# A change to a kernel

A Trainium2 kernel in raw Bass. Each change is traced through the code before it is run; then its result is given, and at the end why.

## The inputs

From the reference program:

~~~python
D_MODEL = 1024
BATCH = 1
SEQ = 512
DEPTH = 2
CTX_LEN = 256
GRID_W = 64
BLOCK = 128
WINDOW = 128
ROPE_BASE = 10000.0
EPS = 1e-6
N_MOD = 6
D_FF = 4 * D_MODEL
A_HEADS = 4
A_HEAD_DIM = D_MODEL // 8
A_WIDTH = A_HEADS * A_HEAD_DIM
A_GATES = 4 * A_HEADS
B_HEADS = 8
B_KV_HEADS = 2
B_HEAD_DIM = D_MODEL // 16
B_WIDTH = B_HEADS * B_HEAD_DIM
B_KV_WIDTH = B_KV_HEADS * B_HEAD_DIM
AB_IN = 4 * A_WIDTH + A_GATES + B_WIDTH + 2 * B_KV_WIDTH
AB_OUT = A_WIDTH + B_WIDTH
C_HEADS = 8
C_KV_HEADS = 2
C_HEAD_DIM = D_MODEL // 8
C_WIDTH = C_HEADS * C_HEAD_DIM
C_KV_WIDTH = C_KV_HEADS * C_HEAD_DIM
C_IN = C_WIDTH + 2 * C_KV_WIDTH
D_MIX = D_MODEL
HEAD_DIM = 64
A_WIDTH_2 = A_HEADS * HEAD_DIM
A_CHUNK = 128
B_DK = 64
B_DV = 64
B_WIDTH_2 = B_HEADS * B_DV
B_CONV = 4
B_CHUNK = 64
C_HEADS_2 = 4
C_DK = 32
C_DV = 64
C_KEY = C_HEADS_2 * C_DK
C_WIDTH_2 = C_HEADS_2 * C_DV
C_RANK = 16
C_TAU = 16.0
C_CHUNK = 64
D_FF_2 = 2816
ALPHA = (2.0 * DEPTH) ** 0.25
EPS_2 = 1e-5
def setup_inputs(seed=0):
    out = dict(first_inputs(seed))
    for name, value in second_inputs(seed + 1).items():
        if name != "x":
            out[name + "_2"] = value
    return out
def setup_inputs(seed=0):
    import zlib
    import numpy as np
    out = dict(_drawn_inputs(seed))
    spreads = {}
    factors = {'norm1_g': 3.129,
     'mlstm_norm_g': 8.0,
     'swa_q_norm_g': 8.0,
     'swa_k_norm_g': 8.0,
     'swa_sink': 8.0,
     'c_q_norm_g': 8.0,
     'c_k_norm_g': 8.0,
     'sgu_ln_g_2': 8.0,
     'sgu_ln_b_2': 57.543,
     'sgu_b_2': 3.502,
     'gdn_norm_g_2': 2.838,
     'gla_gate_b_2': 8.0,
     'gla_norm_g_2': 5.131}
    for name, (base, spread) in spreads.items():
        noise = np.random.default_rng([zlib.crc32(name.encode()), seed]).standard_normal(out[name].shape)
        drawn = base * np.exp(spread * noise) if base else spread * noise
        out[name] = __import__('jax').numpy.asarray(drawn.astype(out[name].dtype))
    for name, factor in factors.items():
        out[name] = (out[name] * factor).astype(out[name].dtype)
    return out
~~~

## The kernel

This version passes the check below. Parts that the changes do not touch are left out, as marked.

~~~python
from contextlib import ExitStack
import numpy as np
import concourse.bass as bass
from concourse import mybir
F32 = mybir.dt.float32
F32R = mybir.dt.float32r
ALU = mybir.AluOpType
ACT = mybir.ActivationFunctionType
AX = mybir.AxisListType.X
P = 128
D = 1024
KD = D // P
CTX = 256
SEQ = 512
TOK = CTX + SEQ
# ... lines 16 to 23 left out
ALL = [(0, 384), (384, 768)]
LAT = [(256, 768)]
# ... lines 26 to 28 left out
VECS = [("c", 8), ("c_ctx", 8), ("ada_b", 96), ("norm1_g", 16), ("norm2_g", 16), ("mlstm_g", 4),
# ... lines 30 to 32 left out
        ("gla_gb", 2), ("gla_g", 2), ("eps1", 1), ("eps2", 1), ("epsl", 1), ("one", 1)]
VOFF = {}
_o = 0
for _n, _w in VECS:
    VOFF[_n] = (_o, _w)
# ... lines 38 to 44 stand in the diff
def offsets(names):
    at, out = 0, {}
    for name, cols in names:
        out[name] = at
        at += cols
    return out, at
SHARED_AT, N_SHARED = offsets(SHARED)
FIRST_AT, N_FIRST = offsets(FIRST)
SECOND_AT, N_SECOND = offsets(SECOND)
def consts():
    r, c = np.arange(P)[:, None], np.arange(P)[None, :]
    a = {}
    a["ident"] = (r == c)
    a["ones"] = np.ones((P, P))
    a["blk64"] = (r // 64 == c // 64)
# ... lines 60 to 66 stand in the diff
    a["m_ge"] = (c >= r)
    for name, base, heads in (("self", 0, 4), ("selb", 32, 4), ("sel", 0, 8)):
        a[name] = np.concatenate([np.broadcast_to(r == base + h, (P, P)) for h in range(heads)], 1)
    a["selp"] = np.concatenate([(r == 2 * p + c // 64) for p in range(4)], 1)
    a["m_gla"] = (c >= r) & (c // 64 == r // 64)
    a["bd_gla"] = (r // 32 == np.arange(256)[None, :] // 64)
    t = np.arange(512)[None, :]
    a["rs128"] = np.broadcast_to(t % 128 != 0, (P, 512))
# ... lines 75 to 80 stand in the diff
    row, col = (t // 64).astype(np.float32), (t % 64).astype(np.float32)
    pairs = head_dim // 4
    inv = (np.float32(10000.0) ** (-np.arange(pairs, dtype=np.float32) / np.float32(pairs))).astype(np.float32)
    ang = np.concatenate([inv[:, None] * row[None], inv[:, None] * col[None]], 0)
    reps = P // ang.shape[0]
    return np.tile(np.cos(ang), (reps, 1)).astype(np.float32), np.tile(np.sin(ang), (reps, 1)).astype(np.float32)
def ftiles(w, cols, kt=KD):
    return [(w, k, c, P) for c in range(cols[0], cols[1], P) for k in range(kt)]
def down_tiles(w, rows):
    return [(w, k, c, P) for c in range(0, D, P) for k in range(rows[0], rows[1])]
def lead(w, cols, tiles):
    return ttiles(w, (cols[0], cols[0] + tiles * P)) + ftiles(w, (cols[0] + tiles * P, cols[1]))
# ... lines 93 to 102 left out
def ttiles(w, cols, kt=KD):
    return [(w, k, c, P) for k in range(kt) for c in range(cols[0], cols[1], P)]
# ... lines 105 to 107 left out
def stream():
    s = []
    for c in range(0, ADA_FIRST * P, 512):
        s += ttiles("ada0", (c, c + 512))
    s += lead("ab", (0, 1024), 3) + ftiles("ab", (1536, 2048)) + ftiles("ab", (2064, 2576)) + ftiles("ab", (2576, 2704))
# ... lines 113 to 119 stand in the diff
            if f is None:
                w = f"in{l}"
                s += lead(w, (0, 512), 4) + ftiles(w, (512, 2048)) + ftiles(w, (2048, 2560))
                s += ftiles(f"gates{l}", (0, P)) + ftiles(w, (2576, 2832)) + ftiles(w, (3088, 3344))
                s += ttiles(w, (2832, 3088)) + lead(f"out{l}", (0, D), 4)
# ... lines 125 to 130 left out
class Signal:
    def __init__(self, sem):
        self.sem = sem
        self.seen = {}
    def at(self, who, k):
        return self.seen.get(who, 0) + k + 1
    def advance(self, who, n):
        self.seen[who] = self.seen.get(who, 0) + n
    def next(self, who, step=1):
        self.seen[who] = self.seen.get(who, 0) + step
        return self.seen[who]
class Out:
    def __init__(self, bank, ready, who, freed, reuse):
        self.bank, self.ready, self.who, self.freed, self.reuse = bank, ready, who, freed, reuse
# ... lines 145 to 147 left out
        self.first = 0
# ... lines 149 to 155 left out
def program(nc, xT_d, vec_d, shared_d, first_d, second_d, gup_d, sguw_d, sgub_d, crow_d, ada_d, w_d, out_d):
    with ExitStack() as ctx:
        def sb(name, cols):
            return ctx.enter_context(nc.sbuf_tensor(name, [P, cols], F32))
        def signal(name):
            return Signal(ctx.enter_context(nc.semaphore(name)))
# ... lines 162 to 166 left out
        X, H = XH[:, 0:KD, :], XH[:, KD:2 * KD, :]
        H_r = nc.alloc_sbuf_tensor_at("H_r", [P, KD, TOK], F32R, offset=nc.sbuf_base - KD * TOK * 4)
        ring, ring_lo = with_rounded("ring", [P, RING, SLAB, P])
        ring_hi = ctx.enter_context(nc.sbuf_tensor("ring_hi", [P, RING, SLAB, P], F32R))
        ARENA = 24608
# ... lines 172 to 178 stand in the diff
        small = sb("small", 160)
        PS = ctx.enter_context(nc.psum_tensor("PS", [P, 8, 512], F32))
        def V(name, i=0, n=1):
            return vec[:, VOFF[name][0] + i:VOFF[name][0] + i + n]
        def C(name, i=0, n=P):
            if name in SHARED_AT:
                return con[:, SHARED_AT[name] + i:SHARED_AT[name] + i + n]
            at = FIRST_AT[name] if name in FIRST_AT else SECOND_AT[name]
            return con2[:, at + i:at + i + n]
        def area(at, *dims, of=arena):
            n = int(np.prod(dims))
            assert at + n <= ARENA, (at, n)
            a = of[:, at:at + n]
            if len(dims) == 2:
                return a.rearrange("p (a b) -> p a b", a=dims[0])
            if len(dims) == 3:
                return a.rearrange("p (a b c) -> p a b c", a=dims[0], b=dims[1])
            return a
        vec_loaded = signal("vectors_loaded")
        loaded = signal("inputs_loaded")
        rope_loaded = signal("rope_loaded")
# ... lines 200 to 207 left out
        evac = {"act": signal("evacuated_by_act"), "dve": signal("evacuated_by_dve")}
# ... lines 209 to 211 left out
        dve_step = signal("dve_step")
# ... lines 213 to 226 left out
        def a_link(act, ins):
            ins.then_inc(act_step.sem, 1)
            act.wait_ge(act_step.sem, act_step.next("act"))
        def v_link(dve, ins):
            ins.then_inc(dve_step.sem, 1)
            dve.wait_ge(dve_step.sem, dve_step.next("dve"))
        def end_stage(eng, who):
            eng.drain().then_inc(stage.sem, 1)
            eng.wait_ge(stage.sem, stage.next(who, 3))
# ... lines 236 to 259 left out
        def high_up_to(act, slab):
            while Splits.high < min(slab, N_SLABS):
                n = Splits.high
                act.wait_ge(slab_loaded[n % RING].sem, 16 * (n // RING + 1))
                nc.scalar.activation(ring_hi[:, n % RING, :, :], ring[:, n % RING, :, :], ACT.Copy).then_inc(hi_ready.sem, 1)
# ... lines 265 to 277 left out
        def first_mean_pe(pe):
            pe.wait_ge(part_sum.sem, part_sum.next("pe"))
            pe.matmul(PS[:, 1, :], C("ones"), scratch[:], start=True, stop=True).then_inc(first_mean.sem, 1)
        def row_sums_pe(pe, t):
            if t["sums"] == "mean":
# ... lines 283 to 288 left out
                pe.wait_ge(evac["dve"].sem, o.freed)
                pe.matmul(PS[:, 1, :], C("ones"), X[:, t["m"], lo:hi], start=False, stop=True).then_inc(sum_ready.sem, 1)
                pe.wait_ge(tile_sq.sem, tile_sq.next("pe", KD))
                pe.matmul(PS[:, 0, :], C("ones"), sq_buf(t, t["m"], lo, hi), start=False, stop=True).then_inc(sum_ready.sem, 1)
# ... lines 293 to 297 left out
            for i, (lo, hi) in enumerate(t["segs"]):
                pe.wait_ge(tile_sq.sem, tile_sq.at("pe", (KD - 1) * n + i))
                pe.matmul(PS[:, i, 0:hi - lo], C("ones"), sq_buf(t, t["m"], lo, hi), start=False, stop=True).then_inc(sum_ready.sem, 1)
            tile_acc.advance("pe", (KD - 2) * n)
            tile_sq.advance("pe", KD * n)
        def squares_act(act, t):
# ... lines 304 to 306 left out
            if t["sums"] == "mean":
                for k in range(KD - 2) if m == KD - 3 else range(m, m + 1) if m >= KD - 2 else ():
                    act.wait_ge(mean_used.sem, mean_used.next("act"))
                    buf = sq_buf(t, k, *t["segs"][0])
                    nc.scalar.activation(buf, buf, ACT.Square).then_inc(tile_sq.sem, 1)
                return
            for o, (lo, hi) in zip(t["outs"], t["segs"]):
                act.wait_ge(evac["dve"].sem, o.freed)
                nc.scalar.activation(sq_buf(t, m, lo, hi), X[:, m, lo:hi], ACT.Square).then_inc(tile_sq.sem, 1)
# ... lines 316 to 327 left out
        def sums_ahead_dve(dve, t):
# ... lines 329 to 333 left out
            if m == KD - 3:
# ... lines 335 to 337 left out
                nc.vector.tensor_scalar(mean[:], PS[:, 1, :], 2.0 / D, None, ALU.mult).then_inc(first_used.sem, 1)
# ... lines 339 to 343 left out
        def sums_dve(dve, t):
# ... lines 345 to 348 left out
            dve.wait_ge(evac["dve"].sem, o.freed)
# ... lines 350 to 364 left out
        def gemm_pe(pe, tiles):
            at = 0
            while at < len(tiles):
                unit = tiles[at:at + tiles[at].get("together", 1)]
                at += len(unit)
                for o in [o for t in unit for o in t["outs"]]:
                    if o.reuse:
# ... lines 372 to 377 stand in the diff
                        pe.wait_ge(unit[0]["input_ready"][0].sem, unit[0]["input_ready"][1][k])
                    for t in unit:
                        w_hi, w_lo, last_of_slab = split_tiles(pe, t["n"])
                        for o, (lo, hi) in zip(t["outs"], t["segs"]):
                            x_hi, x_lo = t["rhs"](k, lo, hi)
# ... lines 383 to 387 left out
                                    ins = pe.matmul(PS[:, o.bank, 0:t["n"] * P], x, w.rearrange("p a b -> p (a b)"), **flags)
                            if k == kt - 1:
                                ins.then_inc(mm_done.sem, 1)
                        if last_of_slab:
                            if k == kt - 1:
# ... lines 393 to 398 stand in the diff
            tiles[0]["together"] = n
            for t in tiles[:n]:
                t["last_slab"] = tiles[n - 1]["last_slab"]
            return tiles
        ada_loaded = [signal(f"ada_half_loaded{i}") for i in range(ADA_SLOTS)]
# ... lines 404 to 439 left out
        def gain(l, s, n):
# ... lines 441 to 448 left out
        def gemm_evac(eng, who, tiles):
            for i, t in enumerate(tiles + [dict(late=None), dict(late=None)]):
                if who == "act" and i >= 2 and tiles[i - 2]["late"]:
                    tiles[i - 2]["late"](eng)
                if i >= len(tiles):
                    continue
                if who == "act":
# ... lines 456 to 461 stand in the diff
                    split_up_to(eng, t["last_slab"] + 3)
                    for n in t.get("ada_sum", []):
# ... lines 464 to 469 stand in the diff
                    if o.who == who:
                        eng.wait_ge(mm_done.sem, o.ready)
                        width = hi - lo if t["mode"] == "F" else t["n"] * P
                        t["ev"](eng, PS[:, o.bank, 0:width], lo, hi).then_inc(evac[who].sem, 1)
# ... lines 474 to 477 left out
        banks = Banks()
# ... lines 479 to 483 left out
        def ftile(rhs, segs, who, ev, kt=KD, post=None, late=None):
            return dict(mode="F", n=1, kt=kt, segs=segs, rhs=rhs, ev=ev, post=post, late=late, outs=[banks.take(who) for _ in segs],
                        last_slab=planned(kt))
        def ttile(rhs, toks, n, who, ev):
            return dict(mode="T", n=n, kt=KD, segs=[(P * t, P * t + P) for t in toks], rhs=rhs, ev=ev, post=None, late=None,
                        outs=[banks.take(who) for _ in toks], last_slab=planned(KD * n))
        XHI = area(18464, KD, TOK, of=arena_r)
        XHI2 = area(20480, KD, SEQ, of=arena_r)
        def x_h(k, lo, hi):
# ... lines 493 to 512 left out
        def split_dve(src, second, segs):
            def fn(dve):
                for k in range(KD):
                    for lo, hi in segs:
                        split_input(dve, src, second, k, lo, hi)
                    split_ahead(dve, k, 3)
            return fn
        def copy_act(dst, scale=1.0):
# ... lines 521 to 526 stand in the diff
            return ev
        def copy_dve(dst):
            def ev(eng, ps, lo, hi):
                return nc.vector.tensor_copy(dst(lo, hi), ps)
            return ev
        def rows_dve_to(pieces, first):
            def ev(eng, ps, lo, hi):
                for dst, at, n in pieces:
                    ins = nc.vector.tensor_copy(dst[0:n, lo - first:hi - first], ps[at:at + n])
                return ins
# ... lines 537 to 558 left out
        def inverse_roots(act, segs, eps, centred):
# ... lines 560 to 564 left out
            def power(i):
                r = root(i)[:, 0:segs[i][1] - segs[i][0]]
                nc.scalar.activation(r, r, ACT.Exp, scale=-0.5).then_inc(std_ready.sem, 1)
# ... lines 568 to 581 left out
        def first_squares_act(act, segs):
            for k in range(KD):
                if k % 3 == 0:
                    fetch_slab(act, ACT_SLABS[k // 3])
                for lo, hi in segs:
                    nc.scalar.activation(tmp_sq[:, k, lo:hi], X[:, k, lo:hi], ACT.Square).then_inc(sq_ready.sem, 1)
            nc.scalar.activation(small[:, 159:160], V("one"), ACT.Ln)
        def first_sums_pe(pe, segs):
            for i, (lo, hi) in enumerate(segs):
                pe.wait_ge(first_acc.sem, first_acc.at("pe", (KD - 2) * len(segs) + i))
                pe.matmul(PS[:, i, 0:hi - lo], C("ones"), tmp_sq[:, 0, lo:hi], start=True, stop=True).then_inc(sum_ready.sem, 1)
# ... lines 593 to 647 left out
        def modulate(l, n):
            def affine(act, k, lo, hi):
                for s, a, b in streams(lo, hi):
                    ins = nc.scalar.activation(H[:, k, a:b], H[:, k, a:b], ACT.Identity,
                                               bias=mods[:, l, s, 24 * n + k:24 * n + k + 1], scale=amul[:, l, s, n, k:k + 1])
                return ins
            return affine
        def layer_norm_affine(name, l):
            def affine(act, k, lo, hi):
                return nc.scalar.activation(X[:, k, lo:hi], H[:, k, lo:hi], ACT.Identity, bias=V(name + "_b", 8 * l + k),
                                            scale=V(name + "_g", 8 * l + k))
# ... lines 659 to 662 left out
        def ada_act(act):
# ... lines 664 to 667 left out
            nc.scalar.activation(cs[:, :, 1], V("c_ctx", 0, 8), ACT.Silu).then_inc(silu_c.sem, 1)
# ... lines 669 to 672 left out
            for i in range(N_ADA):
                act.wait_ge(ada_out.sem, i + 1)
                nc.scalar.activation(ada_rows[0:2, 512 * i:512 * i + 512], PS[0:2, 2 + i, :], ACT.Copy).then_inc(ada_row.sem, 1)
        def later_loads(act):
# ... lines 677 to 679 left out
            act.dma_start(con2[:, 0:FIRST_AT["cos128"]], first_d[:, 0:FIRST_AT["cos128"]]).then_inc(first_loaded.sem, 16)
# ... lines 681 to 704 left out
        def ada_dve(dve):
# ... lines 706 to 709 left out
            dve.wait_ge(std_ready.sem, std_ready.next("dve", len(ALL)))
# ... lines 711 to 721 left out
        HSQ, HRS = 4, 8
        def head_norm(items, at):
            sq = [area(at + 512 * i, 512) for i in range(HSQ)]
# ... lines 725 to 728 left out
            def act_fn(act):
                for g in range(0, len(items), per):
                    group = range(g, min(g + per, len(items)))
                    for i in group:
                        if i >= HSQ:
                            act.wait_ge(hn_sum.sem, hn_sum.at("act", i - HSQ))
                        nc.scalar.activation(sq[i % HSQ][:, 0:width(items[i])], items[i][0], ACT.Square).then_inc(hn_sq.sem, 1)
                    for i in group:
                        act.wait_ge(hn_sum.sem, hn_sum.at("act", i))
                        if i >= HRS:
                            act.wait_ge(hn_done.sem, hn_done.at("act", i - HRS))
                        it = items[i]
                        ins = nc.scalar.activation(rs[i % HRS][:, 0:width(it)], PS[:, i % 8, 0:width(it)], ACT.Ln, bias=V(it[4]), scale=it[3])
                    a_link(act, ins)
                    for i in group:
                        r = rs[i % HRS][:, 0:width(items[i])]
                        nc.scalar.activation(r, r, ACT.Exp, scale=-0.5).then_inc(hn_std.sem, 1)
                hn_sum.advance("act", len(items))
                hn_done.advance("act", len(items))
            def pe_fn(pe):
                for i, it in enumerate(items):
                    pe.wait_ge(hn_sq.sem, hn_sq.at("pe", i))
                    if i >= 8:
                        pe.wait_ge(hn_std.sem, hn_std.at("pe", i - 8))
                    pe.matmul(PS[:, i % 8, 0:width(it)], C(it[2]), sq[i % HSQ][:, 0:width(it)], start=True, stop=True).then_inc(hn_sum.sem, 1)
                hn_sq.advance("pe", len(items))
                hn_std.advance("pe", len(items))
            def dve_fn(dve):
                for i, (src, dst, _, _, _, gain, extra) in enumerate(items):
                    r = rs[i % HRS][:, 0:src.shape[-1]]
                    dve.wait_ge(hn_std.sem, hn_std.at("dve", i))
                    ins = nc.vector.scalar_tensor_tensor(out=dst, in0=src, scalar=gain, in1=r, op0=ALU.mult, op1=ALU.mult)
                    if extra is not None:
                        v_link(dve, ins)
                        ins = nc.vector.tensor_tensor(dst, dst, extra, ALU.mult)
                    ins.then_inc(hn_done.sem, 1)
                hn_std.advance("dve", len(items))
            return pe_fn, act_fn, dve_fn
        rope_rot, rope_used = signal("rotated_ready"), signal("rotated_used")
        def rope(tiles, d, at):
            def pe_fn(pe):
                for i, t in enumerate(tiles):
                    if i >= 4:
                        pe.wait_ge(rope_used.sem, rope_used.at("pe", i - 4))
# ... lines 773 to 780 stand in the diff
                    nc.vector.tensor_tensor(tmp, PS[:, i % 4, :], C(f"sin{d}", 0, 512), ALU.mult)
                    v_link(dve, nc.vector.tensor_tensor(t, t, C(f"cos{d}", 0, 512), ALU.mult))
                    nc.vector.tensor_tensor(t, t, tmp, ALU.add).then_inc(rope_used.sem, 1)
                rope_rot.advance("dve", len(tiles))
            return pe_fn, dve_fn
        at_s, at_nb, at_p = signal("scores_ready"), signal("minus_max_ready"), signal("exp_ready")
        at_n, at_t, at_tc = signal("probs_normed"), signal("probs_turned"), signal("turned_probs_copied")
        at_o, at_oc = signal("head_outputs_ready"), signal("head_outputs_copied")
        def attention(groups, scale, p_at, pt_at, by_diagonal):
            units = [(g, j) for g in groups for j in range(4)]
            probs = [area(p_at + 768 * i, 768) for i in range(3)]
            turned = [area(pt_at + 3072 * i, 6, 512) for i in range(2)]
# ... lines 793 to 803 left out
            def pe_fn(pe):
                for i in range(n + 3):
                    if i < n:
                        g, j = units[i]
                        if i >= 2:
                            pe.wait_ge(at_p.sem, at_p.at("pe", i - 2))
                        ins = pe.matmul(PS[:, 2 * (i % 2), 256:512], g["q"][j], g["k"][j][:, 0:CTX], start=True, stop=True)
                        if g["lat"]:
# ... lines 812 to 827 stand in the diff
                        kts = key_tiles(g)
                        pe.wait_ge(at_n.sem, at_n.at("pe", u))
                        if u >= 1:
                            pe.wait_ge(at_tc.sem, at_tc.at("pe", u - 1))
                        for t in range(len(kts)):
# ... lines 833 to 840 left out
            def dve_fn(dve):
                for i in range(n + 1):
                    if i < n:
                        g, j = units[i]
                        dve.wait_ge(at_s.sem, at_s.at("dve", i))
                        for c_, mask in g["masks"]:
                            s_c = s_all(i, g)[:, c_:c_ + P]
                            ins = nc.vector.tensor_tensor(s_c, s_c, C(mask), ALU.add)
                        if g["masks"]:
                            v_link(dve, ins)
                        v_link(dve, nc.vector.tensor_reduce(col(i, 0), s_all(i, g), AX, ALU.max))
                        if g["sinks"]:
                            v_link(dve, nc.vector.tensor_scalar(col(i, 1), col(i, 0), scale, g["sinks"][j], ALU.mult, ALU.max))
                            ins = nc.vector.tensor_scalar(col(i, 2), col(i, 1), -1.0, None, ALU.mult)
                        else:
                            ins = nc.vector.tensor_scalar(col(i, 2), col(i, 0), -scale, None, ALU.mult)
                        ins.then_inc(at_nb.sem, 1)
                    if i >= 1:
                        u = i - 1
                        g, j = units[u]
                        dve.wait_ge(at_p.sem, at_p.at("dve", u))
                        if g["sinks"]:
                            v_link(dve, nc.vector.tensor_tensor(col(u, 3), col(u, 3), col(u, 4), ALU.add))
                        v_link(dve, nc.vector.reciprocal(col(u, 5), col(u, 3)))
                        if by_diagonal:
                            if u >= 3:
                                dve.wait_ge(at_t.sem, at_t.at("dve", u - 3))
                            nc.vector.tensor_scalar(diag(u), C("ident"), col(u, 5), None, ALU.mult).then_inc(at_n.sem, 1)
                        else:
                            nc.vector.tensor_scalar(probs[u % 3][:, 0:nk(g)], probs[u % 3][:, 0:nk(g)], col(u, 5), None,
                                                    ALU.mult).then_inc(at_n.sem, 1)
                at_s.advance("dve", n)
                at_p.advance("dve", n)
                at_t.advance("dve", n)
            def act_fn(act):
                for i in range(n + 4):
                    if i < n:
                        g, j = units[i]
                        act.wait_ge(at_nb.sem, at_nb.at("act", i))
                        if i >= 3:
                            act.wait_ge(at_t.sem, at_t.at("act", i - 3))
                        if g["sinks"]:
                            nc.scalar.activation(col(i, 4), g["sinks"][j], ACT.Exp, bias=col(i, 2))
                        nc.scalar.activation(probs[i % 3][:, 0:nk(g)], s_all(i, g), ACT.Exp, bias=col(i, 2), scale=scale,
                                             accum_out=col(i, 3)).then_inc(at_p.sem, 1)
                    if 2 <= i < n + 2:
                        u = i - 2
                        g, j = units[u]
                        gi = u // 4
                        act.wait_ge(at_t.sem, at_t.at("act", u))
                        if j == 0 and gi >= 2:
                            act.wait_ge(at_o.sem, at_o.at("act", gi - 2))
# ... lines 893 to 900 stand in the diff
                at_t.advance("act", n)
                at_o.advance("act", len(groups))
            return pe_fn, act_fn, dve_fn
        qa, ka, oa, qb = (area(3072 * i, 4, TOK) for i in range(4))
        kb, gi, gf = area(12288, TOK), area(13056, TOK), area(13824, TOK)
        va = area(14592, 6, 4 * 129).rearrange("p t (h c) -> p t h c", h=4)
        vb = area(17688, 6, P)
        def to(dst):
            return lambda lo, hi: dst[:, lo:hi]
# ... lines 910 to 922 left out
        def residual(l, gate, m):
            def ev(eng, ps, lo, hi):
                for s, a, b in streams(lo, hi):
                    ins = nc.vector.scalar_tensor_tensor(out=X[:, m, a:b], in0=ps[:, a - lo:b - lo],
                                                         scalar=mods[:, l, s, gate + m:gate + m + 1],
                                                         in1=X[:, m, a:b], op0=ALU.mult, op1=ALU.add)
                return ins
# ... lines 930 to 935 left out
        def split_hidden(h_hi, h, h_lo):
            def post(dve, o, lo, hi):
                dve.wait_ge(evac[o.who].sem, o.freed)
# ... lines 939 to 951 left out
        def mlp_plans(l, segs):
# ... lines 953 to 956 left out
            def relu_sq(m):
                def ev(eng, ps, lo, hi):
                    d = h[:, m, lo - off:hi - off]
                    a_link(eng, nc.scalar.activation(d, ps, ACT.Relu))
                    return nc.scalar.activation(d, d, ACT.Square)
# ... lines 962 to 986 left out
        def gates_act(act):
# ... lines 988 to 991 left out
            nc.scalar.activation(T1, T1, ACT.Ln, bias=V("one")[0:64]).then_inc(gate_act.sem, 1)
# ... lines 993 to 1040 left out
        def mlstm_pe(pe):
# ... lines 1042 to 1058 left out
            for n, (i, s) in enumerate(STEPS):
# ... lines 1060 to 1067 left out
                for d in range(2):
                    a, b, _ = reach(d, s, lo, hi)
                    for u in range(a // P, b // P):
                        first = 0 if d == 0 or lo else u
                        last = lo // P + u if d == 0 else hi // P - 1
# ... lines 1073 to 1075 left out
        def mlstm_act(act):
# ... lines 1077 to 1081 left out
            for n, (i, s) in enumerate(STEPS):
# ... lines 1083 to 1087 left out
                for d in range(2):
                    a, b, q = reach(d, s, lo, hi)
                    bias = gt[:, s, d, h:h + 1]
# ... lines 1091 to 1142 left out
        def mlstm_out_act(act):
            rs = small[:, 136:160]
            a_link(act, nc.scalar.activation(rs, rs, ACT.Ln, bias=V("eps1"), scale=1.0 / P))
            nc.scalar.activation(rs, rs, ACT.Exp, scale=-0.5).then_inc(mo_std.sem, 1)
# ... lines 1147 to 1181 left out
        def b_groups():
            out = []
            for blk in range(NT):
                if blk < NCT:
                    lat, masks = None, []
                else:
                    a, b = max(blk - 1, NCT), min(blk + 2, NT)
                    lat = (a * P, b * P)
                    masks = [(CTX + (t - a) * P, m) for t, m in ((blk - 1, "neg_ge"), (blk + 1, "neg_le")) if a <= t < b]
                for kv in range(2):
                    heads = [4 * kv + j for j in range(4)]
                    half = [64 * (h % 2) for h in heads]
                    def put(ps, kv=kv, blk=blk):
                        for par in range(2):
                            ins = nc.scalar.activation(H[64 * par:64 * par + 64, 4 + 2 * kv:6 + 2 * kv, blk * P:blk * P + P],
                                                       ps[:, par::2, :], ACT.Copy)
                        return ins
                    out.append(dict(q=[qb[o:o + 64, h // 2, blk * P:blk * P + P] for h, o in zip(heads, half)],
# ... lines 1200 to 1219 stand in the diff
                for kv in range(2):
                    def put(ps, kv=kv, blk=blk):
                        return nc.scalar.activation(H[:, 4 * kv:4 * kv + 4, CTX + blk * P:CTX + blk * P + P], ps, ACT.Copy)
                    out.append(dict(q=[qc[:, 4 * kv + j, blk * P:blk * P + P] for j in range(4)], k=[kc[:, kv, :]] * 4,
                                    v=lambda kt, kv=kv: vc[:, kt, P * kv:P * kv + P], lat=(CTX, TOK), masks=[], sinks=None, put=put, m=P))
# ... lines 1225 to 1238 left out
        def ffn_plans(l):
# ... lines 1240 to 1243 left out
            for q in range(PARTS[2]):
                up = []
                for m in range(n):
                    a = ftile(x_x, LAT, "act", lambda eng, ps, lo, hi, m=m: nc.scalar.activation(h[:, m, :], ps, ACT.Silu))
                    def times(eng, ps, lo, hi, m=m, gate_out=a["outs"][0]):
                        eng.wait_ge(evac["act"].sem, gate_out.freed)
# ... lines 1250 to 1252 left out
                def add_to(m, first):
                    def ev(eng, ps, lo, hi):
                        return nc.vector.scalar_tensor_tensor(out=X[:, m, lo:hi], in0=X[:, m, lo:hi], scalar=ALPHA if first else 1.0, in1=ps,
                                                              op0=ALU.mult, op1=ALU.add)
# ... lines 1257 to 1263 left out
        def conv_dve(l, t):
            y, x = area(SC + 2048 + 512 * (t % 4), 512), qkv[:, t, :]
            tap = [V("conv", 48 * l + 12 * i + t) for i in range(4)]
            def post(dve, o, lo, hi):
                dve.wait_ge(evac[o.who].sem, o.freed)
# ... lines 1269 to 1300 left out
        def mix_plan():
            def ev_for(m):
                def ev(eng, ps, lo, hi):
                    return nc.vector.scalar_tensor_tensor(out=X[:, m, lo:hi], in0=X[:, m, lo:hi], scalar=ALPHA, in1=ps,
                                                          op0=ALU.mult, op1=ALU.add)
# ... lines 1306 to 1330 left out
        def units_pe(pe, l):
# ... lines 1332 to 1357 left out
            for h in range(4):
                o = 64 * (h % 2)
                for n in range(NLT):
                    dst = PS[o:o + 64, h // 2, P * n:P * n + P]
# ... lines 1362 to 1382 left out
        def units_act(act, l):
# ... lines 1384 to 1387 left out
            nc.scalar.activation(e1, e1, ACT.Ln, bias=V("one")).then_inc(ga_log.sem, 1)
# ... lines 1389 to 1394 left out
            nc.scalar.activation(rstd[:], rstd[:], ACT.Exp, scale=-0.5).then_inc(sg_std.sem, 1)
# ... lines 1396 to 1399 left out
            nc.scalar.activation(kdec, kdec, ACT.Exp).then_inc(ga_exp.sem, 1)
            act.wait_ge(sg_t.sem, sg_t.next("act"))
            nc.scalar.activation(Y[:, 6, :], PS[:, 2, :], ACT.Copy)
            nc.scalar.activation(Y[:, 7, :], PS[:, 3, :], ACT.Copy).then_inc(sg_tc.sem, 1)
            act.wait_ge(ga_kt.sem, ga_kt.next("act"))
            nc.scalar.activation(kdt, PS[:, 5, :].rearrange("p (a b) -> p a b", a=4), ACT.Copy).then_inc(ga_ktc.sem, 1)
# ... lines 1406 to 1468 left out
        def rows_act(act, l):
# ... lines 1470 to 1475 left out
            nc.scalar.activation(small[0:8, 56:57], V("a_log", l)[0:8], ACT.Exp).then_inc(gr_exp.sem, 1)
# ... lines 1477 to 1479 left out
            nc.scalar.activation(R4[64:72, :], s1, ACT.Exp).then_inc(gr_r4.sem, 1)
            act.wait_ge(gr_t.sem, gr_t.next("act"))
            nc.scalar.activation(R4T, PS[:, 0, :].rearrange("p (a b) -> p a b", a=4), ACT.Copy).then_inc(gr_tc.sem, 1)
        def rows_dve(dve, l):
# ... lines 1484 to 1495 left out
            for i in range(8):
# ... lines 1497 to 1502 left out
                src = heads(PS[:, (i + 1) % 8, :])
# ... lines 1504 to 1507 left out
        def rows_pe(pe, l):
            def turn(i):
# ... lines 1510 to 1607 left out
        def form_act(act):
            for h in range(8):
                act.wait_ge(so_arg.sem, so_arg.next("act"))
                nc.scalar.activation(pt_of(h).all, pt_of(h).all, ACT.Exp).then_inc(so_exp.sem, 1)
        def solve_act(act):
            for g in range(2):
                act.wait_ge(so_y.sem, so_y.next("act"))
                for q in (1, 3):
                    nc.scalar.activation(Y32[quad(q), 16 * g:16 * g + 16, :], PS[quad(q), q - 1 + g, :].rearrange("p (m c) -> p m c", m=16),
                                         ACT.Copy).then_inc(so_yc.sem, 1)
            for g in range(2):
                act.wait_ge(so_off.sem, so_off.next("act"))
                nc.scalar.activation(X64[quad(1), 16 * g:16 * g + 16, 0:32], PS[quad(1), 4 + g, :].rearrange("p (m c) -> p m c", m=16),
                                     ACT.Copy, scale=-1.0).then_inc(so_offa.sem, 1)
            for r in range(4):
# ... lines 1623 to 1625 left out
                nc.scalar.activation(Y64[TOP, 8 * (r % 2):8 * (r % 2) + 8, :], PS[TOP, r, :].rearrange("p (m c) -> p m c", m=8),
                                     ACT.Copy).then_inc(so_zc.sem, 1)
# ... lines 1628 to 1691 left out
        S = area(11264, 4, P)
# ... lines 1693 to 1738 left out
        def rec_act(act):
            nc.scalar.activation(egx[0:8, :], de[0:8, :], ACT.Exp).then_inc(re_eg0.sem, 1)
            act.wait_ge(re_gt.sem, re_gt.next("act"))
            nc.scalar.activation(gtot, PS[:, 0, 0:16].rearrange("p (q n) -> p q n", q=4), ACT.Exp).then_inc(re_gtx.sem, 1)
            for n in range(4):
# ... lines 1744 to 1746 left out
                nc.scalar.activation(uu, PS[:, 3 if n == 0 else 2, :], ACT.Copy).then_inc(re_u.sem, 1)
# ... lines 1748 to 1774 left out
        def rope_act(act):
            act.dma_start(con2[:, FIRST_AT["cos128"]:N_FIRST], first_d[:, FIRST_AT["cos128"]:N_FIRST]).then_inc(rope_loaded.sem, 16)
        def second_loads(l):
            def fn(act):
                if l == 0:
                    act.dma_start(con2[:, 0:N_SECOND], second_d).then_inc(small_loaded.sem, 16)
# ... lines 1781 to 1788 left out
        def add(pe=None, act=None, dve=None, barrier=True):
            stages.append((pe, act, dve, barrier))
        def add_gemm(tiles, before=None):
            tiles[0]["input_ready"] = (xlo_ready, Fresh.need)
            def act_fn(e):
                if before:
                    before(e)
                gemm_evac(e, "act", tiles)
            add(lambda e: gemm_pe(e, tiles), act_fn, lambda e: gemm_evac(e, "dve", tiles), barrier="sums" not in tiles[-1])
        class Norms:
            affine = 0
        def add_norm(segs, eps, centred, affine, last=False):
            Norms.affine += KD * len(segs)
            def dve_fn(e):
                norm_dve(e, segs, centred, last)
            add(None, lambda e: norm_act(e, segs, eps, centred, affine), dve_fn, barrier=last)
            split_tiles_of(segs)
        def add_split(src, second, segs):
            add(None, lambda e: (high_up_to(e, Splits.high + 1), high_up_to(e, Splits.high + 1)), split_dve(src, second, segs), barrier=False)
            split_tiles_of(segs)
        add(ada_pe, lambda e: (ada_act(e), later_loads(e)), ada_dve)
        add(None, lambda e: scaled_act(e, ALL, modulate(0, 0)), lambda e: first_norm_dve(e, ALL), barrier=False)
        split_tiles_of(ALL)
        Norms.affine += KD * len(ALL)
        add_gemm(ab_plan(), before=silu_rows_act)
# ... lines 1814 to 1818 left out
        add(dup_pe, dup_act, None)
        add(*attn_b)
        add_split(H, False, ALL)
        add_gemm(out_plan(0, ALL))
        add_norm(ALL, "eps1", False, modulate(0, 1))
# ... lines 1824 to 1831 stand in the diff
        add_norm(LAT, "eps1", False, modulate(1, 1))
        add_gemm(mlp_plans(1, LAT))
        add_split(X, True, LAT)
        for l in range(2):
# ... lines 1836 to 1872 left out
        def _(sp):
# ... lines 1874 to 1881 left out
            for k in range(KD):
                sp.wait_ge(affine_done.sem, Norms.affine - KD + k + 1)
                sp.dma_start(out_d[P * k:P * k + P, :], X[:, k, CTX:TOK]).then_inc(stored.sem, 16)
            sp.wait_ge(stage.sem, 3 * sum(barrier for _, _, _, barrier in stages))
            sp.wait_ge(stored.sem, 16 * KD)
def kernel(**inputs):
# ... lines 1888 to 1898 left out
    packed = dict(
# ... lines 1900 to 1908 left out
        eps1=np.full((P, 1), EPS1), eps2=np.full((P, 1), EPS2), epsl=np.full((P, 1), EPSL), one=np.ones((P, 1)))
# ... lines 1910 to 1913 left out
        for c, n, at in pieces:
# ... lines 1915 to 1928 left out
    shared, first, second = consts()
# ... lines 1930 to 1934 left out
    ins, args = {}, []
# ... lines 1936 to 1943 left out
~~~

## The check

Each version is built for the chip and then run in the instruction-level simulator with its race detector on. The run must end, and the outputs must be finite and agree with the reference within bounds. A version can fail by a data race, a semaphore race, a deadlock, NaN or inf, wrong values, a read of memory that it has not written, or a refusal by the build. The simulator fills memory that was never written with NaN and refuses most reads of bytes that still belong to an earlier tile.

## Change 1, to the kernel above

~~~diff
--- before.py
+++ after.py
@@ -38,7 +38,7 @@
     _o += _w
 NVEC = _o
 SHARED = [("ident", 128), ("ones", 128), ("blk64", 128), ("neg_ge", 128), ("neg_le", 128)]
-FIRST = [("rot64", 128), ("rot128", 128), ("dup0", 128), ("dup1", 128), ("self", 512), ("selb", 512),
+FIRST = [("rot64", 128), ("dup0", 128), ("dup1", 128), ("self", 512), ("selb", 512),
          ("cos64", 512), ("sin64", 512), ("cos128", 512), ("sin128", 512)]
 SECOND = [("m_ge", 128), ("sel", 1024), ("selp", 512), ("m_gla", 128), ("bd_gla", 256),
           ("rs128", 512), ("rs64", 512)]
@@ -60,7 +60,7 @@
     def rot(n):
         h = n // 2
         return np.where((c % n < h) & (r == c + h), -1.0, 0.0) + np.where((c % n >= h) & (r == c - h), 1.0, 0.0)
-    a["rot64"], a["rot128"] = rot(64), rot(128)
+    a["rot64"] = rot(64)
     a["dup0"], a["dup1"] = (r == c % 64), (r == 64 + c % 64)
     a["neg_ge"] = np.where(c >= r, 0.0, NEG)
     a["neg_le"] = np.where(c <= r, 0.0, NEG)
@@ -75,6 +75,7 @@
     a["rs64"] = np.broadcast_to(t % 64 != 0, (P, 512))
     a["cos64"], a["sin64"] = rope_tables(64)
     a["cos128"], a["sin128"] = rope_tables(128)
+    a["sin128"] = np.where(r < 64, a["sin128"], -a["sin128"])
     return [np.concatenate([np.asarray(a[n], np.float32) for n, _ in group], 1) for group in (SHARED, FIRST, SECOND)]
 def rope_tables(head_dim):
     t = np.arange(SEQ)
@@ -113,7 +114,8 @@
     s += ftiles("gates", (0, P))
     s += ttiles("ab", (1024, 1536)) + ttiles("ab", (2704, 2832))
     s += lead("abo", (0, D), 3) + mlp_stream(["m1_0"], "m2_0", FF1, PARTS[0], 3)
-    s += lead("cw", (0, 1280), 4) + ttiles("cw", (1280, 1536)) + lead("co", (0, D), 4)
+    s += [("cw", k, c, P) for k in range(KD) for c in (1024, 1152, 0, 128)] + ftiles("cw", (256, 1024))
+    s += ttiles("cw", (1280, 1536)) + lead("co", (0, D), 4)
     s += mlp_stream(["m1_1"], "m2_1", FF1, PARTS[1], 4)
     for l in range(2):
         for f in ("f", None, "g"):
@@ -172,7 +174,7 @@
         arena, arena_r = with_rounded("arena", [P, ARENA])
         vec = sb("vec", NVEC)
         con = sb("con", N_SHARED)
-        con2 = sb("con2", max(N_FIRST, N_SECOND))
+        con2 = sb("con2", max(N_FIRST, N_SECOND + 4 * P))
         mods = ctx.enter_context(nc.sbuf_tensor("mods", [P, 2, 2, 48], F32))
         amul = ctx.enter_context(nc.sbuf_tensor("amul", [P, 2, 2, 2, 8], F32))
         cs = ctx.enter_context(nc.sbuf_tensor("cs", [P, 8, 2], F32))
@@ -372,6 +374,8 @@
                         pe.wait_ge(evac[o.reuse[0]].sem, o.reuse[1])
                 kt = unit[0]["kt"]
                 for k in range(kt):
+                    if k in unit[0].get("beside_pe_at", {}):
+                        unit[0]["beside_pe_at"][k](pe)
                     if k == 0 and unit[0].get("sums") == "mean" and unit[0]["m"] == KD - 3:
                         first_mean_pe(pe)
                     if "input_ready" in unit[0]:
@@ -393,6 +397,8 @@
                                 Weights.used.append((mm_done, t["outs"][-1].ready))
                             else:
                                 used_up(ins)
+                if "beside_pe" in unit[-1]:
+                    unit[-1]["beside_pe"](pe)
             if "sums" in tiles[-1]:
                 row_sums_pe(pe, tiles[-1])
         def together(tiles, n):
@@ -456,6 +462,8 @@
                     high_up_to(eng, t["last_slab"] + 3)
                     for n in t.get("ada_load", []):
                         ada_fetch(eng, n)
+                    if "beside_act" in t:
+                        t["beside_act"](eng)
                 if who == "act" and "sums" in t:
                     squares_act(eng, t)
                 if who == "dve":
@@ -464,6 +472,8 @@
                         ada_half(eng, n)
                     if "ada_close" in t:
                         ada_close(eng, *t["ada_close"])
+                    if "beside_dve" in t:
+                        t["beside_dve"](eng)
                     if "sums" in t:
                         sums_ahead_dve(eng, t)
                 for o, (lo, hi) in zip(t["outs"], t["segs"]):
@@ -521,6 +531,35 @@
             def ev(eng, ps, lo, hi):
                 return nc.scalar.activation(dst(lo, hi), ps, ACT.Copy, scale=scale)
             return ev
+        def copy_square(dst, sq):
+            def ev(eng, ps, lo, hi):
+                nc.scalar.activation(dst(lo, hi), ps, ACT.Copy)
+                return nc.scalar.activation(sq(lo, hi), ps, ACT.Square)
+            return ev
+        bn_sum, bn_std = signal("head_sums_beside_ready"), signal("head_std_beside_ready")
+        def norm_beside(group, mat, scale, gain, rotate, turn):
+            def pe_fn(pe):
+                for j, (src, sq, o) in enumerate(group):
+                    pe.wait_ge(evac["act"].sem, o.freed)
+                    if bn_sum.seen.get("pe", 0) >= 2:
+                        pe.wait_ge(bn_std.sem, bn_sum.seen["pe"] - 1)
+                    pe.matmul(PS[:, j, 0:src.shape[-1]], C(mat), sq, start=True, stop=True).then_inc(bn_sum.sem, 1)
+                    bn_sum.advance("pe", 1)
+            def act_fn(act):
+                for j, (src, sq, o) in enumerate(group):
+                    act.wait_ge(bn_sum.sem, bn_sum.next("act"))
+                    ins = nc.scalar.activation(sq, PS[:, j, 0:src.shape[-1]], ACT.Ln, bias=V("eps1"), scale=scale)
+                a_link(act, ins)
+                for src, sq, o in group:
+                    nc.scalar.activation(sq, sq, ACT.Exp, scale=-0.5).then_inc(bn_std.sem, 1)
+            def dve_fn(dve):
+                for src, sq, o in group:
+                    dve.wait_ge(bn_std.sem, bn_std.next("dve"))
+                    ins = nc.vector.scalar_tensor_tensor(out=src, in0=src, scalar=gain, in1=sq, op0=ALU.mult, op1=ALU.mult)
+                v_link(dve, ins)
+                for t, tmp in turn:
+                    rotate(dve, t, tmp)
+            return pe_fn, act_fn, dve_fn
         def func_act(dst, func):
             def ev(eng, ps, lo, hi):
                 return nc.scalar.activation(dst(lo, hi), ps, func)
@@ -773,8 +812,6 @@
                     pe.matmul(PS[:, i % 4, :], C(f"rot{d}"), t, start=True, stop=True).then_inc(rope_rot.sem, 1)
                 rope_used.advance("pe", len(tiles))
             def dve_fn(dve):
-                if d == 128:
-                    dve.wait_ge(rope_loaded.sem, 16)
                 for i, t in enumerate(tiles):
                     tmp = area(at + 512 * (i % 2), 512)
                     dve.wait_ge(rope_rot.sem, rope_rot.at("dve", i))
@@ -812,16 +849,20 @@
                             lo, hi = g["lat"]
                             ins = pe.matmul(PS[:, 2 * (i % 2) + 1, 0:hi - lo], g["q"][j], g["k"][j][:, lo:hi], start=True, stop=True)
                         ins.then_inc(at_s.sem, 1)
-                    if i >= 3 and (i - 3) % 4 == 3:
-                        gi, g = (i - 3) // 4, units[i - 3][0]
+                    if i >= 6:
+                        gi, quarter = (i - 6) // 4, (i - 6) % 4
+                        g = groups[gi]
                         kts = key_tiles(g)
-                        pe.wait_ge(at_tc.sem, at_tc.at("pe", i - 3))
-                        if gi >= 2:
-                            pe.wait_ge(at_oc.sem, at_oc.at("pe", gi - 2))
-                        for t, kt in enumerate(kts):
-                            ins = pe.matmul(PS[0:g["m"], 6 + gi % 2, :], g["v"](kt), turned[gi % 2][:, t, :],
+                        if quarter == 0:
+                            pe.wait_ge(at_tc.sem, at_tc.at("pe", 4 * gi + 3))
+                            if gi >= 2:
+                                pe.wait_ge(at_oc.sem, at_oc.at("pe", gi - 2))
+                        last = gi == len(groups) - 1
+                        for t in range(0 if last else len(kts) * quarter // 4, len(kts) if last else len(kts) * (quarter + 1) // 4):
+                            ins = pe.matmul(PS[0:g["m"], 6 + gi % 2, :], g["v"](kts[t]), turned[gi % 2][:, t, :],
                                             start=(t == 0), stop=(t == len(kts) - 1))
-                        ins.then_inc(at_o.sem, 1)
+                        if last or quarter == 3:
+                            ins.then_inc(at_o.sem, 1)
                     if 2 <= i < n + 2:
                         u = i - 2
                         g, j = units[u]
@@ -893,8 +934,9 @@
                         kt = len(key_tiles(g))
                         src = PS[:, 4:6, :].rearrange("p a b -> p (a b)")[:, 0:kt * P].rearrange("p (a b) -> p a b", a=kt)
                         nc.scalar.activation(turned[gi % 2][:, 0:kt, j * P:j * P + P], src, ACT.Copy).then_inc(at_tc.sem, 1)
-                    if i >= 4 and (i - 4) % 4 == 3:
-                        gi, g = (i - 4) // 4, units[i - 4][0]
+                    if i == n + 3 or (i >= 10 and (i - 10) % 4 == 0):
+                        gi = len(groups) - 1 if i == n + 3 else (i - 10) // 4
+                        g = groups[gi]
                         act.wait_ge(at_o.sem, at_o.at("act", gi))
                         g["put"](PS[0:g["m"], 6 + gi % 2, :].rearrange("p (h q) -> p h q", h=4)).then_inc(at_oc.sem, 1)
                 at_nb.advance("act", n)
@@ -1200,20 +1242,42 @@
                                     k=[kd[o:o + 64, kv, :] for o in half], v=lambda kt, kv=kv: vb[:, kt, 64 * kv:64 * kv + 64],
                                     lat=lat, masks=masks, sinks=[V("sink", h) for h in heads], put=put, m=64))
             return out
-        attn_b = attention(b_groups(), 64 ** -0.5, 3072, 18464, True)
+        attn_b = attention(b_groups(), 64 ** -0.5, 3072, 18464, False)
         qc = area(0, 8, 512)
         kc = area(4096, 2, TOK)
         vc = area(5632, 6, 256)
+        sqk, sqq = area(7168, 2, TOK), area(8704, 8, 512)
+        turn_c = [area(12800 + 512 * i, 512) for i in range(2)]
+        def rotate_c(dve, t, tmp):
+            sin = C("sin128", 0, 512)
+            nc.vector.tensor_tensor(tmp[0:64], t[64:128], sin[64:128], ALU.mult)
+            nc.vector.tensor_tensor(tmp[64:128], t[0:64], sin[0:64], ALU.mult)
+            v_link(dve, nc.vector.tensor_tensor(t, t, C("cos128", 0, 512), ALU.mult))
+            nc.vector.tensor_tensor(t, t, tmp, ALU.add)
         def c_plan():
-            t = [ftile(x_h, LAT, "act", copy_act(to_lat(qc[:, m, :]))) for m in range(8)]
-            t += [ftile(x_h, ALL, "dve", copy_dve(to(kc[:, m, :]))) for m in range(2)]
+            banks.first = 2
+            t = [ftile(x_h, ALL, "act", copy_square(to(kc[:, m, :]), to(sqk[:, m, :]))) for m in range(2)]
+            t += [ftile(x_h, LAT, "act", copy_square(to_lat(qc[:, m, :]), to_lat(sqq[:, m, :]))) for m in range(8)]
             t.append(ttile(x_h, range(NT), 2, "act", copy_act(lambda lo, hi: vc[:, lo // P, :])))
+            banks.first = 0
+            def k_group(m):
+                return norm_beside([(kc[:, m, a:b], sqk[:, m, a:b], o) for (a, b), o in zip(ALL, t[m]["outs"])], "ones", 1.0 / P, V("c_k"),
+                                   rotate_c, [(kc[:, m, CTX:TOK], turn_c[0])])
+            def q_group(m):
+                return norm_beside([(qc[:, i, :], sqq[:, i, :], t[2 + i]["outs"][0]) for i in (m, m + 1)], "ones", 1.0 / P, V("c_q"),
+                                   rotate_c, [(qc[:, m + i, :], turn_c[i]) for i in range(2)])
+            for at, g in ((4, k_group(0)), (5, k_group(1)), (6, q_group(0)), (7, q_group(2)), (8, q_group(4))):
+                t[at]["beside_pe"], t[at + 1]["beside_act"], t[at + 1]["beside_dve"] = g
+            last_pe, t[10]["beside_act"], t[10]["beside_dve"] = q_group(6)
+            t[10]["beside_pe_at"] = {3: last_pe}
+            first_turn = t[5]["beside_dve"]
+            def first_dve(dve):
+                dve.wait_ge(rope_loaded.sem, 16)
+                first_turn(dve)
+            t[5]["beside_dve"] = first_dve
             return together(t, 4)
         def to_lat(dst):
             return lambda lo, hi: dst[:, lo - CTX:hi - CTX]
-        qk_norm_c = head_norm([(qc[:, m, :], qc[:, m, :], "ones", 1.0 / P, "eps1", V("c_q"), None) for m in range(8)]
-                              + [(kc[:, m, a:b], kc[:, m, a:b], "ones", 1.0 / P, "eps1", V("c_k"), None) for m in range(2) for a, b in ALL], 18432)
-        rope_c = rope([qc[:, m, :] for m in range(8)] + [kc[:, m, CTX:TOK] for m in range(2)], 128, 18432)
         def c_groups():
             out = []
             for blk in range(NLT):
@@ -1824,8 +1888,6 @@
         add_gemm(mlp_plans(0, ALL))
         add_norm(ALL, "eps1", False, modulate(1, 0))
         add_gemm(c_plan(), before=rope_act)
-        add(*qk_norm_c)
-        add(rope_c[0], None, rope_c[1])
         add(*attn_c)
         add_split(H, False, LAT)
         add_gemm(out_plan(1, LAT))
~~~

### Trace

1. Hunks in order.
- FIRST loses `rot128`, so later offsets drop by 128. `consts` stops making it, and `sin128` gets a minus sign on rows 64 and up.
- `stream()` reorders the `cw` weights to columns 1024, 1152, 0, 128 k-major, then 256..1024, then 1280..1536.
- The width of `con2` becomes `max(N_FIRST, N_SECOND + 4 * P)`.
- `gemm_pe` gains `beside_pe_at` and `beside_pe`. `gemm_evac` gains `beside_act` and `beside_dve`.
- New: `copy_square` and `norm_beside`, which uses semaphores `bn_sum` and `bn_std` and PSUM banks 0 and 1.
- `rope` loses its `rope_loaded` wait.
- In attention the PE products are cut into quarters (banks 6, 7) and `put` moves later.
- `attn_b` goes to `by_diagonal=False`.
- `c_plan` is rewritten with arena areas `sqk`, `sqq` and `turn_c`. The two stages `qk_norm_c` and `rope_c` go.

2. Constants. FIRST: 3*128 + 2*512 + 2*512 puts `cos128` at 2432, and N_FIRST = 3456. N_SECOND = 128+1024+512+128+256+512+512 = 3072, and +512 gives 3584. The old width was max(3584, 3072) = 3584, so there is no growth. The only printed user of `rot128` is `C(f"rot{d}")` with d = 128, and `rope_c` is removed. Any left-out use of the tail still finds 3584 columns.

3. Is the rotation sign right? The old matmul gave out[c] = -t[c+64] for c < 64 and t[c-64] above, times sin[c]. `rope_tables(128)` has 64 angle rows tiled twice, so sin[c+64] = sin[c]. The new `tmp[0:64]` = t[64:128] * (-sin[64:128]), and `tmp[64:128]` = t[0:64] * (+sin[0:64]). These are equal to the old values. Both inputs of each op start at the same partition (64/64, then 0/0), so the two-quadrant hazard that the Trainium skill's VectorE page describes does not arise.

4. Ordering inside `rotate_c`. The in-place `t*cos` follows two reads of `t`, all on VectorE, whose queue is strict FIFO. The read-after-write cases matter more. `v_link(dve, ins)` stands between the norm and the first read of `t`. The v_link on the cos product stands before the add, and its completion follows both `tmp` writes. `turn_c[0]` is rewritten by a later group only after further links. Closed.

5. Weight order. `together(t, 4)` covers k0, k1, q0, q1. PE loops k outside and tiles inside, which asks for columns 1024, 1152, 0, 128 per k, as streamed. Then q2..q7 ask for 256..1024, column-major with k inside, as `ftiles` gives. The v columns are unchanged. The count is 32+48+16 = 96 tiles, as before.

6. Banks. With `banks.first = 2` there are six banks. The first unit has 2+2+1+1 = 6 outs, filling them once. The later q tiles have one out each, and v has six outs. The body of `Banks` is left out, but `self.first` already exists. The side sums go to `PS[:, j, ...]`, j = 0 or 1. Does the preceding unbarriered norm still read banks 0 and 1? The first side matmul waits on `evac["act"]` for k0, which ACT issues after its norm work. PE has also waited on `xlo_ready`, which DVE gives from the normalised input. No main tile writes 0 or 1 under this setting.

7. Semaphores of `norm_beside`. Sums are numbered s = 0..11. Matmul s >= 2 waits `bn_std >= s-1`, so Exp s-2 is done, and before it `a_link` has completed both Ln reads of the bank. s=2 waits 1, s=3 waits 2, s=11 waits 10. ACT waits bn_sum 1, 2, ..., 12 before each Ln overwrites `sq`, so the PE read of `sq` is over. DVE waits bn_std 1..12. Each semaphore has a single incrementing engine.

8. Can the interleave deadlock?
- k0's sums follow PE unit 4 and need the k0 evacuations, done well before ACT's `t[5]["beside_act"]`.
- At unit 7, q_group(2) needs the evacuations of t[4] and t[5]. ACT evacuates t[5] after k0's act part, whose sums PE issued after unit 4.
- At unit 8, q_group(4) needs t[6] and t[7]. ACT handles t[7] after q0's act part, whose sums were issued after unit 6.
- The last one, in t[10] at k = 3, needs t[8] and t[9]. t[9]'s evacuation follows q_group(4)'s act part, whose sums came after unit 8. It also needs std 9 and 10, from that same part.
No PE wait here points at ACT's work on t[10]. `high_up_to` and `split_up_to` run before each side function, so the weights for the pending PE tile are not held behind it. The ring size is left out.

9. Data readiness. `copy_square` issues Copy then Square, and the evac increment is on Square, so FIFO completion covers both. PE reads `sq` after `o.freed`, and DVE reads `src` after `bn_std`. `kc[:, m, CTX:TOK]` spans both segments, and both norms precede the link. `rope_loaded >= 16` is waited in `first_dve` on t[5], the first reader of cos128 and sin128; later readers are on the same engine. The rope DMA is started by `before=rope_act`.

10. Areas. qc 0..4096, kc ..5632, vc ..7168, sqk 7168..8704, sqq 8704..12800, turn_c 12800..13824, all below XHI at 18464. The old MLP hidden reads on PE precede the c matmuls in PE order, so the evacuations come after them. Where the norm keeps temporaries is left out, though the xlo chain places its printed work earlier.

11. Attention quarters, n = 4G. Group gi runs at PE i = 4gi+6..4gi+9. The last group starts at i = n+2, quarter 0, and the loop ends there, so `last` does all its tiles. With two key tiles the ranges are empty, 0..1, empty, 1..2; with 5, 0..1, 1..2, 2..3, 3..5. Quarter 3 is never empty, `start` falls on t = 0, and every tile occurs once. Scores use banks 0-3 and turns 4-5, so the open group in bank 6 or 7 keeps its has_written bits.

12. Reuse of `turned`. ACT overwrites slot gi%2 for gi+2 at its i = 4gi+10 after `at_o(gi)`, incremented at PE i = 4gi+9. That PE trip needs at_p 4gi+7 and at_tc 4gi+6, both from earlier ACT trips. The `put` of gi is at ACT 4gi+10, and PE needs at_oc at 4gi+14. The last trips: put G-2 at n+2 and put G-1 at n+3. At i = n+3, (n-7)%4 = 1, so no other group's put falls on that trip.

13. `attn_b` without the diagonal: probs are scaled in place after at_p, at_n follows, and ACT rewrites a slot after `at_t(i-3)`. The PE branch is left out. The DVE branch is complete, and the result is mathematically the same.

14. Weighing. No fault appears. The remaining risks are unseen: two more semaphores, hidden side work on banks 0/1 or in arena 7168..13824, and the unseen PE branch. The riskiest new access is the side matmul rewriting banks 0/1 and then ACT overwriting `sq`. It is closed by `pe.wait_ge(bn_std.sem, bn_sum.seen["pe"] - 1)` and `act.wait_ge(bn_sum.sem, bn_sum.next("act"))`. The forecast is a pass.

Verdict before the run: it passes the check (chance of passing: 85 in 100).

### Result

The version failed with a data race.

~~~text
RaceCondition: Single-core race (core 0)
WRITE(arena) without proper synchronization with prior op READ(arena) which is DVE instruction #1411, but this WRITE is only synchronized with DVE instructions through #1410.
Prior Instruction I-25539 : DVE TensorTensor wait:S[dve_step]>=438 out=[dt.float32@arena_set+12800:[[24608, 64], [1, 512]]] in=[dt.float32@arena_set+1579264:[[24608, 64], [1, 512]], dt.float32@con2_set+232320:[[3584, 64], [1, 512]]] op=AluOpType.mult 
Current Instruction I-25541 : DVE TensorTensor out=[dt.float32@arena_set+4352:[[24608, 128], [1, 512]]] in=[dt.float32@arena_set+4352:[[24608, 128], [1, 512]], dt.float32@con2_set+2432:[[3584, 128], [1, 512]]] op=AluOpType.mult  update:S[dve_step]++1
~~~

## Trying a fix

The message reports a write after a read inside `rotate_c`. The prior I-25539 is the `tmp[0:64]` product: it reads `t[64:128]` (arena+1579264 = 64*24608+4352) and is DVE #1411. The current I-25541 is the in-place `t*cos`, writing `kc[:, 0, CTX:TOK]` at 4096+256 = 4352. The norm's `v_link`, wait 438, covers DVE only through #1410, and neither product between is waited on. Step 4 relied on queue order, which does not show that a read has finished. The change set this off by replacing the `rot128` matmul with partition-swapped reads of `t`. The repair must supply a wait between both products and the write; a link on the second product covers both, as the norm's single link does for its group. All rotations share this function.

~~~diff
--- before.py
+++ after.py
@@ -1252,5 +1252,5 @@
             sin = C("sin128", 0, 512)
             nc.vector.tensor_tensor(tmp[0:64], t[64:128], sin[64:128], ALU.mult)
-            nc.vector.tensor_tensor(tmp[64:128], t[0:64], sin[0:64], ALU.mult)
+            v_link(dve, nc.vector.tensor_tensor(tmp[64:128], t[0:64], sin[0:64], ALU.mult))
             v_link(dve, nc.vector.tensor_tensor(t, t, C("cos128", 0, 512), ALU.mult))
             nc.vector.tensor_tensor(t, t, tmp, ALU.add)
~~~

The cosine product now starts after a counted completion that covers both reads of `t`; the existing link still covers the add. Reused `turn_c` slots lie behind the next norm's link. `v_link` raises `dve_step` and its expected count together, so each of the ten rotations adds one matched step and no space. The first rotation stopped the run, so later groups and attention may still hide a fault, but their printed waits look complete. Chance of passing: 85 in 100.

The patched version passed the check.

The pass confirms that a completion wait before the in-place product closes the race, and shows no second fault behind it; the patched version was not run on a chip. The patch cures the fault in the check and keeps the change whole. All ten rotations run through `rotate_c`, and the printed code shows no other place to mend.

## Why change 1 failed

The rule, from the message, is that this write needs a wait or an explicit drain covering the earlier read, even on one engine. Before the change `rope` took `tmp` from PSUM, and `rope_rot` closed the PE read.

On a chip the held rule of the Trainium skill's VectorE page applies: the output quadrant moves from 2 (`tmp[64:128]`) to 0, so the in-place product starts only after every earlier Vector instruction. By that model only the checker objects.

The trace in hindsight. Step 4 went wrong. It names the exact pair, "The in-place `t*cos` follows two reads of `t`", and closes it with "all on VectorE, whose queue is strict FIFO". That takes issue order for completion order. The VectorE page warns that its DRAIN does not make a same-engine read-after-write safe, and the code itself puts `v_link` between dependent VectorE instructions. Write-after-read was treated as needing nothing, and no line was quoted for it.

Writing down the waits would have shown the gap: one before the first product, the next only after the in-place product had been issued.

Step 14's "No fault appears" rests in part on step 4. Its favoured risk, banks 0 and 1, was not what the message reported, and the patched version passed with those waits unchanged.

To carry over. Where VectorE reads a tile and a later VectorE instruction overwrites it, as when a matmul-based rotation becomes VectorE reads and an in-place update, look for a completion wait that covers every such read before the overwrite; under this check VectorE's queue order does not close a write-after-read.
